# A change to a kernel

A Trainium2 kernel in raw Bass. Each change is traced through the code before it is run; then its result is given, and at the end why.

## The inputs

From the reference program:

~~~python
D_MODEL = 1024
BATCH = 1
SEQ = 256
DEPTH = 1
HEAD_DIM = 64
ATT_WIDTH = D_MODEL // 2
RWKV_WIDTH = D_MODEL - ATT_WIDTH
ATT_HEADS = ATT_WIDTH // HEAD_DIM
RWKV_HEADS = RWKV_WIDTH // HEAD_DIM
MIX_WIDTH = ATT_WIDTH + RWKV_WIDTH
DILATED_PATTERNS = ((128, 1), (512, 4), (2048, 16))
DECAY_LORA = 64
AAA_LORA = 64
GATE_LORA = 128
SHIFT_WIDTH = 3 * RWKV_WIDTH + DECAY_LORA + AAA_LORA + GATE_LORA
IN_WIDTH = 3 * ATT_WIDTH + SHIFT_WIDTH
PEER_N_KEYS = 128
PEER_N_EXPERTS = PEER_N_KEYS * PEER_N_KEYS
PEER_HEADS = 8
PEER_KEY_DIM = 256
PEER_TOPK = 16
PEER_TOKEN_BLOCK = 128
NORM_EPS = 1e-6
LNX_EPS = 64e-5
MASK_VALUE = -1e30
DEPTH_2 = 2
ROPE_THETA = 10000.0
GM_HEADS = D_MODEL // 2 // HEAD_DIM
GM_CHUNK = 128
NSA_HEADS = D_MODEL // 2 // HEAD_DIM
NSA_KV = NSA_HEADS // 4
NSA_HPG = NSA_HEADS // NSA_KV
CMP_LEN = 32
CMP_STRIDE = 16
SEL_BLOCK = 64
SEL_TOPN = 8
WINDOW = 512
Q_BLOCK = 128
POOL_WIDTH = D_MODEL // 2
POOL_WINDOWS = (2, 4, 8, 16)
S5_GROUP_CH = 16
def setup_inputs(seed=0):
    out = dict(first_inputs(seed))
    for name, value in second_inputs(seed + 1).items():
        if name != "x":
            out[name + "_2"] = value
    return out
def setup_inputs(seed=0):
    import zlib
    import numpy as np
    out = dict(_drawn_inputs(seed))
    spreads = {}
    factors = {'norm1_g': 2.911,
     'q_norm_g': 8.0,
     'k_norm_g': 8.0,
     'w_decay_up': 5.082,
     'k_k': 3.239,
     'lnx_g': 5.521,
     'lnx_b': 31.437,
     'norm2_g': 7.29}
    for name, (base, spread) in spreads.items():
        noise = np.random.default_rng([zlib.crc32(name.encode()), seed]).standard_normal(out[name].shape)
        drawn = base * np.exp(spread * noise) if base else spread * noise
        out[name] = __import__('jax').numpy.asarray(drawn.astype(out[name].dtype))
    for name, factor in factors.items():
        out[name] = (out[name] * factor).astype(out[name].dtype)
    return out
~~~

## The kernel

This version passes the check below. Parts that the changes do not touch are left out, as marked.

~~~python
from collections import namedtuple
from contextlib import ExitStack, contextmanager
import numpy as np
import concourse.bass as bass
from concourse import mybir
F32 = mybir.dt.float32
F32R = mybir.dt.float32r
U32 = mybir.dt.uint32
ACT = mybir.ActivationFunctionType
ALU = mybir.AluOpType
AXX = mybir.AxisListType.X
P = 128
# ... lines 13 to 16 left out
HD = 64
NH = 8
# ... lines 19 to 48 left out
HALF = P // 2
LEVELS = (2, 4, 8, 16, 32)
# ... lines 51 to 54 left out
def constant_matrices():
# ... lines 56 to 61 left out
    for x in range(2):
        mine = slice(x * HD, (x + 1) * HD)
# ... lines 64 to 73 left out
    for d in range(2):
# ... lines 75 to 77 left out
        mine = slice(d * HALF, (d + 1) * HALF)
        after = (j > i) if d == 0 else (j < i)
# ... lines 80 to 103 left out
def build(nc, A):
    with ExitStack() as ctx:
# ... lines 106 to 123 left out
        ps = ctx.enter_context(nc.psum_tensor("ps", [P, 8, 512], F32))
# ... lines 125 to 141 left out
        def stage(clear=()):
            mine, other = sets[stages[0] % 2], sets[1 - stages[0] % 2]
            again = stages[0] > 0
            stages[0] += 1
            with nc.Block() as block:
                if again:
                    @block.gpsimd
                    def _(pool):
                        pool.sem_clear(range(other[0].num, other[0].num + len(other)))
# ... lines 151 to 175 left out
        def product(out, tile, k, source, start, stop, turns=0, token_major=False, src=None):
# ... lines 177 to 179 left out
            for p, (a, b) in enumerate(((0, 0), (0, 1), (1, 0))):
                left, right = (source[b], w[a]) if token_major else (w[a], source[b])
                last = nc.tensor.matmul(out, left, right, start=(start and p == 0), stop=(stop and p == 2),
                                        skip_group_check=True)
            return last
        def product_both(out, tile, k, source, start, stop):
            n = split_no(tile) % PAIRS
            cols = slice(k * P, (k + 1) * P)
            nc.tensor.matmul(out, wh[:, n, cols], source.rearrange("p a t -> p (a t)"), start=start, stop=stop,
                             skip_group_check=True)
            return nc.tensor.matmul(out[:, 0:S], wl[:, n, cols], source[:, 0, :], start=False, stop=stop,
                                    skip_group_check=True)
        def split_high(act, src, gain, done):
            for k in range(KT):
                nc.scalar.activation(srch[:, k, :], src[:, k, :], ACT.Copy, scale=gain(k) if gain else 1.0
                                     ).then_inc(done, 1)
        def split_low(dve, src, gain, high_part, done):
            for k in range(KT):
                dve.wait_ge(high_part, k + 1)
                nc.vector.scalar_tensor_tensor(srcl[:, k, :], src[:, k, :], gain(k) if gain else 1.0,
                                               srch[:, k, :].bitcast(F32), ALU.mult, ALU.subtract).then_inc(done, 1)
# ... lines 201 to 204 left out
        def mean_square(pe, squared, summed, bank=7):
# ... lines 206 to 209 left out
        def sum_squares(pe, squared, begin, end):
            for k in range(begin, end):
                if squared:
                    pe.wait_ge(squared, k + 1)
                last = nc.tensor.matmul(ps[:, 7, 0:S], mat("ones"), sq[:, k, :], start=(k == 0), stop=(k == KT - 1),
                                        skip_group_check=True)
            return last
        def take_rstd(dve, summed, scaled, root, inverted, bank=7):
# ... lines 218 to 391 left out
        def projection(tmp, names, count, src, evacuate, tok_count=0, tok_evacuate=None, gain=None, copies=False, norm=None,
# ... lines 393 to 407 left out
                def bank(i):
# ... lines 409 to 421 left out
                def scalar(act):
# ... lines 423 to 455 left out
                    begin = tok_count
                    if not tok_count:
                        copy_low(0)
                        begin = 1
# ... lines 460 to 486 left out
                def tensor(pe):
# ... lines 488 to 491 left out
                    for i in range(tok_count):
# ... lines 493 to 495 left out
                        for k in range(KT // 2):
# ... lines 497 to 499 left out
                            for t in range(TT):
                                begins, ends = i % 2 == 0 and k == 0, i % 2 == 1 and k == KT // 2 - 1
# ... lines 502 to 516 left out
                    begin = tok_count
# ... lines 518 to 532 left out
                def vector(dve):
# ... lines 534 to 590 left out
                    begin = tok_count
                    if not tok_count:
                        out(0)
                        begin = 1
# ... lines 595 to 645 left out
        def feed_forward(tmp, names):
# ... lines 647 to 858 left out
            done, squares = counter(), [0]
# ... lines 860 to 961 left out
        def attention(pairs, out, tag, loads=None, given=None):
            NP = len(pairs)
            WIDE = max(sum(u["w"]) for u in pairs)
            ends = [p for p in range(NP) if p == NP - 1 or pairs[p + 1]["j"] != pairs[p]["j"]]
# ... lines 966 to 970 left out
            def blocks(u):
                at, found = 0, []
                for kt in range(len(u["v"][0])):
                    tokens = [t for t in range(TT) if u["w"][t] > kt * P]
# ... lines 975 to 977 left out
            with ExitStack() as tmp, stage() as (block, (scored, shifted, maxed, exped, probs_ready, turned, turned_back,
# ... lines 979 to 992 left out
                def _(pe):
# ... lines 994 to 1002 left out
                    def turn(p):
                        u = pairs[p]
                        pe.wait_ge(probs_ready, p + 1)
                        for x in range(2):
                            if p:
                                pe.wait_ge(turned_back, 2 * p - 1 + x)
                            for kt, tokens, n, at in blocks(u)[0]:
                                for m, t in enumerate(tokens):
                                    dst = ps[0:n, 4 + x, at + m * P:at + (m + 1) * P]
                                    begin = columns(u, t).start + kt * P
# ... lines 1013 to 1018 left out
                    def mix_in(p):
# ... lines 1020 to 1028 left out
                        for kt, tokens, n, at in blocks(u)[0]:
                            for x in range(2):
                                last = nc.tensor.matmul(ps[x * HD:(x + 1) * HD, 6 + group % 2, tokens[0] * P:S],
# ... lines 1032 to 1034 left out
                                                        skip_group_check=True)
# ... lines 1036 to 1044 left out
                def _(dve):
                    n = counter()
                    def shift(p):
# ... lines 1048 to 1064 left out
                        if small[p]:
                            dve.wait_ge(maxed, 2 * p + 2)
                            each = own.rearrange("p x (t n) -> p x t n", t=TT)
                            nc.vector.tensor_tensor(each, each, stat[:, p, 0].unsqueeze(3).broadcast_to(
# ... lines 1069 to 1071 left out
                    def weigh(p):
# ... lines 1073 to 1081 left out
                        if u.get("gate") is not None:
                            nc.vector.tensor_tensor(stat[:, p, 2], stat[:, p, 2], u["gate"], ALU.mult).then_inc(v, n.one())
                            settle()
                        if u["w"][0] == u["w"][1]:
                            each = own.rearrange("p x (t n) -> p x t n", t=TT)
                            nc.vector.tensor_tensor(each, each, stat[:, p, 2].unsqueeze(3).broadcast_to(
                                [P, 2, TT, u["w"][0]]), ALU.mult).then_inc(probs_ready, 1)
                        else:
                            for t in range(TT):
                                part = own[:, :, columns(u, t)]
                                nc.vector.tensor_tensor(part, part, stat[:, p, 2, :, t:t + 1].broadcast_to(
# ... lines 1093 to 1098 left out
                    def low_out(group):
                        low_of(pairs[ends[group]]["j"], ps[:, 6 + group % 2, 0:S])
                    for step in range(NP + 6):
# ... lines 1102 to 1105 left out
                        if given is not None:
                            if step < pairs[0]["j"]:
                                low_of(step, out[:, step, :])
                            if step >= 5 and step - 5 in ends:
                                low_out(ends.index(step - 5))
                @block.scalar
                def _(act):
# ... lines 1113 to 1134 left out
                    def copy_out(group):
                        act.wait_ge(mixed, ends[group] + 1)
                        if given is not None:
                            nc.scalar.activation(srch[:, pairs[ends[group]]["j"], :], ps[:, 6 + group % 2, 0:S], ACT.Copy
                                                 ).then_inc(handed_high, 1)
                            return
                        nc.scalar.activation(out[:, pairs[ends[group]]["j"], :], ps[:, 6 + group % 2, 0:S], ACT.Copy
                                             ).then_inc(out_copied, 1)
                    if given is not None:
                        for k in range(pairs[0]["j"]):
                            nc.scalar.activation(srch[:, k, :], out[:, k, :], ACT.Copy).then_inc(handed_high, 1)
                    for step in range(NP + 4):
# ... lines 1147 to 1150 left out
                        if step >= 4 and step - 4 in ends:
                            copy_out(ends.index(step - 4))
# ... lines 1153 to 1156 left out
        alpha, beta, kappa, rho = (sb(n, [P, 2, 4, S], where=wkv) for n in ("alpha", "beta", "kappa", "rho"))
# ... lines 1158 to 1162 left out
        def late_slot(i):
            slot = i % LATE_RING
            if i >= ADA_LATE - LATE_MORE:
                return rho[:, i - (ADA_LATE - LATE_MORE)].rearrange("p a t -> p (a t)")
            return (alpha, beta, kappa)[slot // 2][:, slot % 2].rearrange("p a t -> p (a t)")
# ... lines 1168 to 1180 left out
        bias = sb("bias", [P, NH, TT, S], where=attn)
        def load_bias(sp):
            sp.dma_start(mats[:, 1:, :], A["mats"][:, 1:, :]).then_inc(mats_in, 16)
            sp.dma_start(lora, A["lora_up"]).then_inc(lora_in, 16)
            for h in range(NH):
# ... lines 1186 to 1193 left out
        with ExitStack() as tmp, stage() as (block, (squared, summed, scaled, root, inverted, spread, c0_ready, c_ready,
# ... lines 1195 to 1202 left out
            def shifted(i):
                return rho[:, i // 4, i % 4, :] if i < 8 else shift_rest[:, i - 8, :]
            @block.sync
            def _(sp):
                for i in range(LATE_W_IN + LATE_RING, LATE_PREP):
                    late_load(sp, i)
                sp.wait_ge(table_in, 16 * NH)
# ... lines 1210 to 1254 left out
            def _(dve):
# ... lines 1256 to 1260 left out
                nc.vector.tensor_copy(c_wide[:, :, 0:1], cs[:, :].unsqueeze(2)).then_inc(c_ready, 1)
# ... lines 1262 to 1282 left out
                for b, name in enumerate(("q_norm_g", "k_norm_g")):
                    cols = slice(1024 * b, 1024 * b + 1024)
# ... lines 1285 to 1307 left out
        v_tok = vtok
# ... lines 1309 to 1315 left out
        ends = sb("ends", [P, 2, 4, 2], where=feat)
        with stage() as (block, (squashed, g_squashed, raised_w, raised_a, sig_w, sig_a, v, omka_ready, sq_ready, summed,
                                 kk_ready, kk_root, kk_inverted, spread, kk_scaled, kd_in, kb_ready, cum_done, exps,
                                 carry_in, late_copied, late_turned, mod_in, gated, g_done, bonus_sum, v_turned, v_copied,
                                 made, bk_turned, ends_in, *_)):
            DECAY = float(np.exp(-0.5))
# ... lines 1322 to 1335 left out
            def _(pe):
# ... lines 1337 to 1340 left out
                def decay_bias(d, c):
                    nc.tensor.matmul(ps[:, W_BANK[d] + c, :], mat("ones")[0:1, :],
                                     decay_row[0:1, 2 * d:2 * d + 2, :].rearrange(flat), start=True, stop=False,
                                     skip_group_check=True)
                def decay_product(d, c):
                    nc.tensor.matmul(ps[:, W_BANK[d] + c, :], zT[0:64, 20, c * P:(c + 1) * P], lora[0:64, d, :],
                                     start=False, stop=True, skip_group_check=True).then_inc(raised_w, 1)
# ... lines 1348 to 1353 left out
                def turn_chunk(bank, src, c):
                    for j in range(4):
                        last = nc.tensor.transpose(ps[:, bank, j * P:(j + 1) * P], src[:, j, c * P:(c + 1) * P],
# ... lines 1357 to 1384 left out
                for n, j in enumerate((0, 2, 1, 3)):
# ... lines 1386 to 1403 left out
                pe.wait_ge(g_done, 1)
# ... lines 1405 to 1409 left out
                for n, (d, i) in enumerate(jobs):
# ... lines 1411 to 1416 left out
                    turn_chunk(JOB_BANK[n], (beta, kappa)[i][:, d], d).then_inc(bk_turned, 1)
            @block.scalar
            def _(act):
# ... lines 1420 to 1437 left out
                for d in range(2):
                    own, other, sign = (upto, before, DECAY) if d == 0 else (before, upto, -DECAY)
# ... lines 1440 to 1443 left out
                    nc.scalar.activation(chunks(rho[:, d]), own, ACT.Exp, scale=-sign).then_inc(exps, 1)
                    nc.scalar.activation(chunks(alpha[:, d]), other, ACT.Exp, scale=-sign if d == 0 else DECAY
                                         ).then_inc(exps, 1)
                    nc.scalar.activation(ends[:, d], ps[:, CUM_BANK:CUM_BANK + 4, P - 1:3 * P + 1:2 * P + 1], ACT.Copy
# ... lines 1448 to 1451 left out
                nc.scalar.activation(gT[:, :, :].rearrange(flat), both, ACT.Copy).then_inc(g_done, 1)
                act.wait_ge(carry_in, 2)
                nc.scalar.activation(carry[:, :, :], carry[:, :, :], ACT.Exp, scale=-DECAY)
                for c in range(TT):
                    act.wait_ge(v_turned, c + 1)
                    nc.scalar.activation(v_tok[:, c, :], ps[:, (0, 7)[c], :], ACT.Copy).then_inc(v_copied, 1)
                for n, (d, i) in enumerate(jobs):
# ... lines 1459 to 1461 left out
            def _(dve):
                n = counter()
                def carry_over(d):
                    dve.wait_ge(ends_in, d + 1)
                    nc.vector.tensor_tensor(carry[:, d, :], ends[:, d, :, 0], ends[:, d, :, 1], ALU.subtract
                                            ).then_inc(carry_in, 1)
                def scaled_by_decay(d):
# ... lines 1469 to 1471 left out
                    nc.vector.tensor_tensor(beta[:, d], beta[:, d], inv2[:, d], ALU.mult).then_inc(made, 1)
                    dve.wait_ge(exps, 3 * d + 2)
                    nc.vector.tensor_tensor(rho[:, d], rho[:, d], rT, ALU.mult)
                    dve.wait_ge(exps, 3 * d + 3)
                    nc.vector.tensor_tensor(alpha[:, d], alpha[:, d], kk[:, :, :], ALU.mult)
# ... lines 1477 to 1501 left out
                dve.wait_ge(spread, 4)
                nc.vector.tensor_tensor(kk[:, :, :].rearrange(flat), kk[:, :, :].rearrange(flat), both, ALU.mult
                                        ).then_inc(kk_scaled, 1)
                dve.wait_ge(late_used, ADA_LATE)
                dve.wait_ge(kk_scaled, 1)
                for d in range(2):
                    nc.vector.tensor_tensor(beta[:, d], kk[:, :, :], aa[:, d], ALU.mult).then_inc(v, n.one())
                scaled_by_decay(0)
                dve.wait_ge(late_turned, 1)
                late_mod(3).then_inc(mod_in, 1)
                scaled_by_decay(1)
                for d in range(2):
                    carry_over(d)
                dve.wait_ge(mod_in, 1)
                nc.vector.scalar_tensor_tensor(gs[:, 1, :], mod[:, 32:40], 1.0, vec_all("norm2_g"), ALU.add, ALU.mult)
                dve.wait_ge(bonus_sum, 2)
                nc.vector.tensor_tensor(bonus[:, :, :].rearrange(flat), both, vT.rearrange(flat), ALU.mult)
        feat.close()
        states = [sb(f"state{d}", [P, NH, HD], where=solve) for d in range(2)]
        cross = sb("cross", [P, NH, HALF], where=solve)
        Y, Lm = ([sb(f"{n}{d}", [P, NH, HALF], where=solve) for d in range(2)] for n in ("prod", "lower"))
        def full(tensor, at):
            return tensor[:, at:at + 4, :].rearrange("p a (b t) -> p (a b) t", t=P)
        def halved(tensor, at):
            return tensor[:, at:at + 2, :].rearrange("p a (b t) -> p (a b) t", t=HALF)
        MT, N1 = [full(hT, 0), full(sq, 0)], [full(hT, 4), full(sq, 4)]
        N2 = [full(zT, 0), full(zT, 8)]
        LT, X, XT = [halved(zT, 4), halved(zT, 12)], [halved(zT, 6), halved(zT, 14)], [halved(mix, 4), halved(mix, 6)]
        G, SA = LT, X
        heads = "p h t -> p (h t)"
        def half_mat(name, d, part=slice(0, P)):
            return mats[part, MAT[name], d * HALF:(d + 1) * HALF]
        def every_head(m, n=NH):
            return m.unsqueeze(1).broadcast_to([m.shape[0], n, m.shape[1]])
        def place_of(h):
            return h % 2 * 4 + h // 2
        def rows(h):
            return slice(HD * (h % 2), HD * (h % 2) + HD)
        def half_rows(b):
            return slice(HALF * b, HALF * b + HALF)
        for first_chunk in (True, False):
            chunk = [0, 1] if first_chunk else [1, 0]
            cols = [slice(c * P, c * P + P) for c in chunk]
            with stage() as (block, (lt_done, x0_done, extra_done, w, *each)):
                (lt_ready, cross_ready, level_in, x_ready, xt_ready, y_done, y_copied, x_done, xt_done, masked, g_done,
                 early_ready, u_done, sa_ready, late_done, late_ready, y_ready, state_ready,
                 x0_masked) = (each[2 * i:2 * i + 2] for i in range(19))
                xt_masked = each[38:40]
                Y_BANK, X_BANK, XT_BANK, G_BANK = ((b, 4 + b) for b in range(4))
                LAST = len(LEVELS) - 1
                def bank_heads(d, b, n=HALF):
# ... lines 1553 to 1565 stand in the diff
                        if turn:
                            for d in range(2):
                                pe.wait_ge(masked[d], turn)
                        for j in range(4):
                            for d in range(2):
                                r = rows(q ^ d)
# ... lines 1572 to 1600 stand in the diff
                            if lv == 0:
# ... lines 1602 to 1656 stand in the diff
                                hv = slice(h * HD, (h + 1) * HD)
                                dst = ps[rows(h), XT_BANK[d], h // 2 * HD:(h // 2 + 1) * HD]
                                nc.tensor.matmul(dst, bk_tok[:, d, 0, hv], SA[d][:, place_of(h), :], start=True, stop=False)
                                last = nc.tensor.matmul(dst, bk_tok[:, d, 1, hv], v_tok[:, chunk[d], hv], start=False,
                                                        stop=True)
                            last.then_inc(state_ready[d], 1)
                @block.scalar
                def _(act):
                    for d in range(2):
                        early, late = half_rows(d), half_rows(1 - d)
                        act.wait_ge(lt_done, d + 1)
                        for b in range(2):
                            r = half_rows(b)
                            nc.scalar.activation(LT[d][r, :, :],
                                                 ps[r, 4 * d:4 * d + 2, :].rearrange("p b (h t) -> p (b h) t", t=P)[:, :, r],
                                                 ACT.Copy).then_inc(lt_ready[d], 1)
                        nc.scalar.activation(cross[early, :, :],
                                             ps[early, 4 * d:4 * d + 2, :].rearrange("p b (h t) -> p (b h) t", t=P)[:, :, late],
                                             ACT.Copy).then_inc(cross_ready[d], 1)
                    for lv in range(len(LEVELS)):
                        for d in range(2):
                            act.wait_ge(y_done[d], lv + 1)
                            if lv:
# ... lines 1680 to 1693 stand in the diff
                        return nc.gpsimd.tensor_tensor(Lm[d][:, :, :], LT[d][:, :, :], every_head(half_mat(f"half_level{b}", d)),
                                                       ALU.mult)
                    for d in range(2):
                        pool.wait_ge(lt_ready[d], 2)
                        lower(d, LEVELS[0]).then_inc(level_in[d], 1)
                    for lv in range(1, len(LEVELS)):
                        for d in range(2):
                            pool.wait_ge(y_done[d], lv)
                            lower(d, LEVELS[lv]).then_inc(level_in[d], 1)
                @block.vector
                def _(dve):
                    def mask_extra(lv, q):
                        dst, mask = ((MT, "strict"), (N1, "upto"), (N2, "upto"))[lv]
                        dve.wait_ge(extra_done, 2 * lv + q + 1)
                        for d in range(2):
                            at = 4 * (q ^ d)
                            nc.vector.tensor_tensor(dst[d][:, at:at + 4, :],
                                                    ps[:, G_BANK[d], :].rearrange("p (h t) -> p h t", t=P),
                                                    every_head(mat(f"{mask}{d}"), 4), ALU.mult).then_inc(masked[d], 1)
                    if first_chunk:
                        for d in range(2):
                            for odd in range(2):
                                nc.vector.memset(states[d][rows(1 - odd), 4 * odd:4 * odd + 4, :], 0.0)
                    for d in range(2):
                        dve.wait_ge(x0_done, d + 1)
                        for q in range(2):
                            nc.vector.tensor_tensor(X[d][:, 4 * q:4 * q + 4, :],
                                                    ps[:, 4 * d + 2 + q, 0:4 * HALF].rearrange("p (h t) -> p h t", t=HALF),
                                                    every_head(half_mat("half_row", d), 4), ALU.mult
                                                    ).then_inc(x0_masked[d], 1)
# ... lines 1724 to 1732 stand in the diff
                                                ALU.subtract).then_inc(xt_ready[d], 1)
                    for lv in range(len(LEVELS)):
                        if lv < 3:
                            mask_extra(lv, 0)
                        for d in range(2):
                            for matrix, bank, done, ready in ((X, 1, x_done, x_ready), (XT, 2, xt_done, xt_ready)):
                                if matrix is X and lv == LAST:
                                    continue
                                dve.wait_ge(done[d], lv + 1)
                                dve.wait_ge(ready[d], lv + 1)
                                nc.vector.tensor_tensor(matrix[d][:, :, :], matrix[d][:, :, :], bank_heads(d, bank),
                                                        ALU.subtract).then_inc(ready[d], 1)
                        if lv < 3:
                            mask_extra(lv, 1)
                    for turn in range(2):
                        for d in range(2):
                            r = half_rows(d ^ turn)
                            dve.wait_ge(u_done[d], turn + 1)
                            nc.vector.tensor_scalar(SA[d][r, :, :].rearrange(heads), ps[r, Y_BANK[d], :], -1.0, None,
                                                    ALU.mult).then_inc(sa_ready[d], 1)
                    for d in range(2):
                        dve.wait_ge(y_ready[d], 1)
                        mine = ysum[:, chunk[d], :].rearrange("p (j q e) -> p q j e", q=2, e=HD)
                        new = ps[:, X_BANK[d], :].rearrange("p (q j e) -> p q j e", q=2, e=HD)
                        if first_chunk:
                            nc.vector.tensor_copy(mine, new)
                        else:
                            nc.vector.tensor_tensor(mine, mine, new, ALU.add)
                    if first_chunk:
                        for d in range(2):
                            dve.wait_ge(state_ready[d], 1)
                            for odd in range(2):
                                nc.vector.tensor_tensor(states[d][rows(odd), 4 * odd:4 * odd + 4, :],
                                                        ps[rows(odd), XT_BANK[d], 0:4 * HD].rearrange("p (j e) -> p j e", e=HD),
                                                        carry[rows(odd), d, :].unsqueeze(2).broadcast_to([HD, 4, HD]),
                                                        ALU.mult)
        solve.close()
        with ExitStack() as tmp, stage() as (block, (v, centred, squared, root, normed, turned, root_in, *_)):
            st = sb("st", [P, 2, 16], where=tmp)
            y = ysum[:, :, :].rearrange("p c (h e) -> p (c h) e", e=HD)
            ysq = sq[:, 0:4, :].rearrange("p a t -> p (a t)").rearrange("p (h e) -> p h e", e=HD)
            @block.scalar
            def _(act):
                act.wait_ge(centred, 1)
                nc.scalar.activation(ysq, y, ACT.Square).then_inc(squared, 1)
                act.wait_ge(root_in, 1)
                nc.scalar.activation(st[:, 1, :], st[:, 1, :], ACT.Sqrt).then_inc(root, 1)
            @block.vector
            def _(dve):
                n = counter()
                nc.vector.tensor_reduce(st[:, 0, :], y, AXX, ALU.add).then_inc(v, n.one())
# ... lines 1784 to 1786 left out
                nc.vector.tensor_tensor(y, y, st[:, 0, :].unsqueeze(2).broadcast_to([P, 16, HD]),
# ... lines 1788 to 1796 left out
                nc.vector.tensor_tensor(y, y, st[:, 1, :].unsqueeze(2).broadcast_to([P, 16, HD]),
# ... lines 1798 to 1826 left out
        best = sb("best", [P, TT, NH, TOPK], where=peer)
        digits = sb("digits", [P, TOPK], where=peer)
        scores = [free[:, :, :].rearrange("p k t -> p (k t)").rearrange("p (s h n) -> p s h n", s=2, h=NH)
# ... lines 1830 to 1832 left out
        HEADS = TT * NH
# ... lines 1834 to 1836 left out
        late = [sem(f"late{i}") for i in range(18)]
        tmp_even = ExitStack()
        with ExitStack() as tmp, stage() as (block, (counted, exp_in, exped, gates_done, dotted, gelued, weighed,
# ... lines 1840 to 1851 left out
            row = sb("row", [P, ROWS, 2 * D], where=tmp)
# ... lines 1853 to 1880 left out
            cmp_gate = sb("cmp_gate", [P, TT, NH], where=nsa)
# ... lines 1882 to 1887 left out
            ws = sb("ws", [P, NH, P], where=gates_in)
            gb = sb("gb", [P, 4, P], where=gates_in)
            even_in = sem("even_in")
            def load_even(sp):
                for dst, name in ((ws[:, :, :], "gm_w"), (gb[:, :, :], "gm_b"), (cos[:, :], "cos"), (sin[:, :], "sin"),
# ... lines 1893 to 1895 left out
                    sp.dma_start(dst, A[name]).then_inc(even_in, 16)
            every = iter(others + late)
# ... lines 1898 to 1902 left out
            def ahead_of(head):
                return head + 3 if head else NH
# ... lines 1905 to 1925 left out
            def _(pool):
                nc.gpsimd.iota(digits[:, :], [[1, TOPK]], base=0, channel_multiplier=0,
                               allow_small_or_imprecise_dtypes=True).then_inc(counted, 1)
# ... lines 1929 to 1941 left out
            def _(pe):
                def query(i):
# ... lines 1944 to 1947 left out
                    def constants():
# ... lines 1949 to 1952 left out
                        for k in range(KT):
                            cols = slice(k * P, (k + 1) * P)
                            nc.tensor.matmul(const_columns(i), wh[:, n, cols], shifts[:, k, :], start=(k == 0),
                                             stop=False, skip_group_check=True)
                            last = nc.tensor.matmul(const_columns(i), wl[:, n, cols], shifts[:, k, :], start=False,
                                                    stop=(k == KT - 1), skip_group_check=True)
# ... lines 1959 to 2002 left out
                def turn(t):
                    pe.wait_ge(query_out, T_QUERY)
                    pe.wait_ge(score_copied, 2 * NH)
# ... lines 2006 to 2010 left out
                for s in range(TT * SLOTS):
# ... lines 2012 to 2015 left out
                    for half in range(2):
                        last = nc.tensor.matmul(y_part(t, half), diag[:, s % DIAGS, :],
                                                row[:, s % ROWS, D + half * 512:D + (half + 1) * 512],
                                                start=(slot == 0), stop=(slot == SLOTS - 1), skip_group_check=True)
# ... lines 2020 to 2031 left out
                    if ahead < NH:
# ... lines 2033 to 2044 left out
            def _(act):
                def gate_exp(head):
                    t, cols = head // NH, slice(head % NH * TOPK, (head % NH + 1) * TOPK)
                    act.wait_ge(exp_in, head + 1)
                    nc.scalar.activation(gates[:, t, cols], best[:, t, head % NH, :], ACT.Exp,
# ... lines 2050 to 2069 left out
                def half_source(t, k):
                    cols = slice(t * P, (t + 1) * P)
# ... lines 2072 to 2105 left out
                for s in range(TT * SLOTS):
# ... lines 2107 to 2132 left out
                    if ahead < NH:
# ... lines 2134 to 2149 left out
            def _(dve):
                n = counter()
                def choose(head, meanwhile):
                    t, h = head // NH, head % NH
# ... lines 2154 to 2158 left out
                    def top16(units):
                        for u, (values, out, places) in enumerate(units):
                            settle(u)
                            nc.vector.max(out[:, 0:8], values).then_inc(chosen, n.one())
                        for values, out, places in units:
                            settle(len(units) - 1)
                            nc.vector.max_index(places[:, 0:8], out[:, 0:8], values).then_inc(chosen, n.one())
                        for values, out, places in units:
                            settle(len(units) - 1)
                            nc.vector.match_replace(values, out[:, 0:8], values, -3e38).then_inc(chosen, n.one())
                        for values, out, places in units:
                            settle(len(units) - 1)
                            nc.vector.max(out[:, 8:16], values).then_inc(chosen, n.one())
                        for values, out, places in units:
                            settle(len(units) - 1)
                            nc.vector.max_index(places[:, 8:16], out[:, 8:16], values).then_inc(chosen, n.one())
                    if head:
                        dve.wait_ge(picked, head)
                    if head < NH:
# ... lines 2178 to 2180 left out
                    nc.vector.tensor_tensor(sums[:, :, :], top[:, 0].unsqueeze(2).broadcast_to(four),
                                            top[:, 1].unsqueeze(1).broadcast_to(four), ALU.add).then_inc(chosen, n.one())
# ... lines 2183 to 2194 left out
                    for half in range(2):
                        settle(1)
                        nc.vector.tensor_tensor(hot[:, half], digits[:, :].unsqueeze(1).broadcast_to(four),
                                                halff[:, half].unsqueeze(2).broadcast_to(four), ALU.is_equal
                                                ).then_inc(chosen, n.one())
                    for half in range(2):
                        settle(1)
                        nc.vector.tensor_tensor(hot[:, half], hot[:, half], atf[:, half].unsqueeze(1).broadcast_to(four),
# ... lines 2203 to 2209 left out
                def finish_gates(head):
                    t, cols = head // NH, slice(head % NH * TOPK, (head % NH + 1) * TOPK)
# ... lines 2212 to 2279 left out
                dve.wait_ge(counted, 1)
# ... lines 2281 to 2333 left out
        with ExitStack() as tmp, stage(late) as (block, (gelu_u, gelu_v, root_in, root, v, normed, w_masked, gated, sig, rotated,
# ... lines 2335 to 2395 left out
            def _(dve):
# ... lines 2397 to 2400 left out
                for kv in range(2):
                    for part in range(2):
                        src = ez[:, 8 + kv, 16 * part:16 * part + 16 * NC_CMP].rearrange("p (n l) -> p l n", l=16)
                        nc.vector.tensor_tensor(blocks[:, kv, 16 * part:16 * part + 16, :], src,
                                                pe_cmp[:, kv, 16 * part:16 * part + 16].unsqueeze(2)
                                                .broadcast_to([P, 16, NC_CMP]), ALU.add).then_inc(pooled, 1)
# ... lines 2407 to 2432 left out
                nc.vector.tensor_tensor(turned_qk[:, :, :], ps[:, 0:3, :].rearrange("p b (c t) -> p (b c) t", t=S),
                                        sin[:, :].unsqueeze(1).broadcast_to([P, 6, S]), ALU.mult).then_inc(v, n.one())
# ... lines 2435 to 2505 left out
        def double(pool, size, parts, until, first):
# ... lines 2507 to 2510 left out
            for part in range(parts):
                of = slice(part * each, (part + 1) * each)
# ... lines 2513 to 2607 left out
        def odd_mixer(tmp, names, came, ffn_written, decay_rows, b_views, work):
# ... lines 2609 to 2645 left out
            def tensor(pe):
# ... lines 2647 to 2685 left out
                def read_out(g):
# ... lines 2687 to 2691 left out
                    for n, (b, part, ready, count) in enumerate(terms):
                        pe.wait_ge(ready, count)
# ... lines 2694 to 2696 left out
                        for i in range(4):
                            last = nc.tensor.matmul(ps[quarter(i), 4 + g, 1:PAIRED], s5_cl[:, part, 4 * g + i, :],
                                                    b[:, i, 0:PAIRED - 1], start=False, stop=(n == 3),
                                                    skip_group_check=True)
                    last.then_inc(out_ready, 1)
                def pool_of(pair):
                    pe.wait_ge(tok_out, pair + 1)
                    for g in (2 * pair, 2 * pair + 1):
                        chans = slice(g * P, (g + 1) * P)
                        bank = pool_bank(g)
                        nc.tensor.matmul(bank[:, 0:P], ozt[:, 0, chans], band[:, g, 0:P], start=True, stop=True,
                                         skip_group_check=True)
                        nc.tensor.matmul(bank[:, P:S], ozt[:, 1, chans], band[:, g, P:S], start=True, stop=False,
                                         skip_group_check=True)
# ... lines 2711 to 2823 left out
            def vector(dve):
# ... lines 2825 to 2828 left out
                def evacuate_tok(pair):
                    dve.wait_ge(tiles_used, split_no(first + FEATURES + 2 * pair + 1) + 1)
                    tt(ozt[:, :, pair * S:(pair + 1) * S], tok_bank(pair).rearrange("p (t f) -> p t f", t=TT),
                       rstd_two[:, :].unsqueeze(2).broadcast_to([P, TT, S]), ALU.mult).then_inc(tok_out, 1)
# ... lines 2833 to 2853 left out
                def add(g):
                    dve.wait_ge(multiplied, 4 * g + 4)
                    tt(a1, a1, a2, ALU.add).then_inc(added, 1)
                    tt(a3, a3, a4, ALU.subtract).then_inc(added, 1)
# ... lines 2858 to 3083 left out
    first = (np.arange(P) < HALF).astype(np.float32)[:, None]
# ... lines 3085 to 3143 left out
~~~

## The check

Each version is built for the chip and then run in the instruction-level simulator with its race detector on. The run must end, and the outputs must be finite and agree with the reference within bounds. A version can fail by a data race, a semaphore race, a deadlock, NaN or inf, wrong values, a read of memory that it has not written, or a refusal by the build. The simulator fills memory that was never written with NaN and refuses most reads of bytes that still belong to an earlier tile. The race detector takes semaphore waits and drains, with what follows from them, as order. Queue order serves between TensorE's matmuls and transposes, except in the row-tile case below; on another engine it does not order a compute instruction's write after an earlier compute instruction's read, whatever the distance. It also counts as data races, when nothing orders them, two engines on one PSUM bank and 32-partition quadrant, reads included; two matmuls from different row tiles of one tiling mode into one bank and quadrant; and two Pool instructions in which different Q7 cores both read or both write the same 16 partitions, the cores being counted from each operand's start partition. A wait on an engine's compute instruction covers its earlier compute instructions. Most reads of SBUF or PSUM bytes last written under another tensor's name are refused, padding included.

## Change 1, to the kernel above

~~~diff
--- before.py
+++ after.py
@@ -1553,13 +1553,24 @@
                     return ps[:, 4 * d + b, 0:NH * HALF].rearrange("p (h t) -> p h t", t=n)
                 @block.tensor
                 def _(pe):
-                    def blocks_of(d, bank, left, right, counted):
+                    def block(d, bank, to, left, right, of, at):
+                        return nc.tensor.matmul(ps[half_rows(to), bank, at * HALF:(at + 1) * HALF],
+                                                left[half_rows(of), at, :], right[half_rows(of), at, :], start=True,
+                                                stop=True)
+                    def lower_product(d):
                         for at in range(NH):
                             for b in range(2):
-                                r = half_rows(b)
-                                last = nc.tensor.matmul(ps[r, bank, at * HALF:(at + 1) * HALF], left[r, at, :],
-                                                        right[r, at, :], start=True, stop=True)
-                        last.then_inc(counted, 1)
+                                last = block(d, Y_BANK[d], 1 - b, Lm[d], X[d], b, at)
+                        last.then_inc(y_done[d], 1)
+                    def inverse_products(d, last_level):
+                        for at in range(NH):
+                            for b in range(2):
+                                if not last_level:
+                                    x_last = block(d, X_BANK[d], b, XT[d], Y[d], 1 - b, at)
+                                last = block(d, XT_BANK[d], 1 - b, Y[d], XT[d], 1 - b, at)
+                            if at == NH - 1 and not last_level:
+                                x_last.then_inc(x_done[d], 1)
+                        last.then_inc(xt_done[d], 1)
                     def extra(lv, q):
                         left, right = ((kappa, alpha), (beta, rho), (kappa, rho))[lv]
                         turn = 2 * lv + q
@@ -1572,29 +1583,50 @@
                                 last = nc.tensor.matmul(ps[:, G_BANK[d], j * P:(j + 1) * P], left[r, d, j, cols[d]],
                                                         right[r, d, j, cols[d]], start=True, stop=True)
                         last.then_inc(extra_done, 1)
-                    def with_state(d, bank, left, matrix, ends):
+                    def of_states(bank, left, swapped):
+                        for d in range(2):
+                            both_heads = states[d][:, :, :].rearrange("p (q j) e -> p j q e", q=2)
+                            for j in range(4):
+                                for b in range(2) if swapped else (None,):
+                                    r = slice(0, P) if b is None else half_rows(1 - b)
+                                    tokens = cols[d] if b is None else slice(cols[d].start + b * HALF,
+                                                                             cols[d].start + (b + 1) * HALF)
+                                    nc.tensor.matmul(ps[r, bank[d], :].rearrange("p (q j e) -> p j q e", q=2, e=HD)[:, j],
+                                                     left[:, d, j, tokens], both_heads[:, j], start=(j == 0), stop=False,
+                                                     skip_group_check=True)
+                    def triangles(bank, matrix, right, begun, swapped, ends):
+                        def put(d, h, of, t, begin):
+                            at = place_of(h)
+                            return nc.tensor.matmul(ps[half_rows(1 - t if swapped else t), bank[d], at * HD:(at + 1) * HD],
+                                                    matrix[d][of, at, t * HALF:(t + 1) * HALF], right(d, h)[of], start=begin,
+                                                    stop=ends, skip_group_check=True)
                         for h in range(NH):
-                            at = place_of(h)
-                            dst = ps[:, bank, at * HD:(at + 1) * HD]
-                            if not first_chunk:
-                                nc.tensor.matmul(dst, left[:, d, h // 2, cols[d]], states[d][:, at, :],
-                                                 start=(h == 0), stop=False, skip_group_check=True)
-                            last = nc.tensor.matmul(dst, matrix[d][:, at, :], v_tok[:, chunk[d], h * HD:(h + 1) * HD],
-                                                    start=(h == 0 and first_chunk), stop=ends, skip_group_check=True)
-                        return last
+                            begin = h == 0 and not begun
+                            put(0, h, slice(0, P), 1, begin)
+                            put(1, h, slice(0, P), 0, begin)
+                            first = put(0, h, half_rows(0), 0, begin)
+                            second = put(1, h, half_rows(1), 1, begin)
+                        return first, second
+                    def values(d, h):
+                        return v_tok[:, chunk[d], h * HD:(h + 1) * HD]
+                    def with_states(bank, left, matrix, swapped):
+                        if not first_chunk:
+                            of_states(bank, left, swapped)
+                        return triangles(bank, matrix, values, not first_chunk, swapped, False)
                     for d in range(2):
                         for h in range(NH):
                             last = nc.tensor.matmul(ps[:, 4 * d + h % 2, h // 2 * P:h // 2 * P + P],
                                                     beta[rows(h), d, h // 2, cols[d]],
                                                     alpha[rows(h), d, h // 2, cols[d]], start=True, stop=True)
                         last.then_inc(lt_done, 1)
-                        for h in range(NH):
-                            for b in range(2):
-                                mine = slice(chunk[d] * P + b * HALF, chunk[d] * P + (b + 1) * HALF)
-                                last = nc.tensor.matmul(
-                                    ps[half_rows(b), 4 * d + 2 + h % 2, h // 2 * HALF:(h // 2 + 1) * HALF],
-                                    alpha[rows(h), d, h // 2, mine], beta[rows(h), d, h // 2, mine], start=True,
-                                    stop=True)
+                        for j in range(4):
+                            for n, (left, right) in enumerate(((alpha, beta), (beta, alpha))):
+                                for h in (2 * j, 2 * j + 1):
+                                    for b in range(2):
+                                        mine = slice(chunk[d] * P + b * HALF, chunk[d] * P + (b + 1) * HALF)
+                                        last = nc.tensor.matmul(
+                                            ps[half_rows(b ^ n), 4 * d + 2 + h % 2, (4 * n + j) * HALF:(4 * n + j + 1) * HALF],
+                                            left[rows(h), d, j, mine], right[rows(h), d, j, mine], start=True, stop=True)
                         last.then_inc(x0_done, 1)
                     for lv in range(len(LEVELS)):
                         for d in range(2):
@@ -1602,55 +1634,53 @@
                                 pe.wait_ge(cross_ready[d], 1)
                             pe.wait_ge(level_in[d], lv + 1)
                             pe.wait_ge(x_ready[d], lv + 1)
-                            blocks_of(d, Y_BANK[d], Lm[d], X[d], y_done[d])
+                            lower_product(d)
                             if lv == 0 and d == 0:
                                 for e in range(2):
                                     pe.wait_ge(x0_masked[e], 2)
+                                    pe.wait_ge(xt_masked[e], 1)
                                 extra(0, 0)
                         if lv in (1, 2):
                             extra(lv, 0)
                         elif lv == 3:
                             for d in range(2):
                                 pe.wait_ge(masked[d], 6)
-                                with_state(d, G_BANK[d], alpha, MT, False).then_inc(g_done[d], 1)
+                            for last, done in zip(with_states(G_BANK, alpha, MT, True), g_done):
+                                last.then_inc(done, 1)
                         elif lv == LAST:
-                            for d in range(2):
-                                with_state(d, X_BANK[d], rho, N2, False)
+                            with_states(X_BANK, rho, N2, False)
                         for d in range(2):
                             pe.wait_ge(y_copied[d], lv + 1)
                             pe.wait_ge(xt_ready[d], lv + 1)
-                            if lv < LAST:
-                                blocks_of(d, X_BANK[d], XT[d], Y[d], x_done[d])
-                            blocks_of(d, XT_BANK[d], Y[d], XT[d], xt_done[d])
+                            inverse_products(d, lv == LAST)
                         if lv < 3:
                             extra(lv, 1)
                     for b, turn in ((0, 0), (1, 1)):
                         for d in range(2):
-                            r = half_rows(d ^ b)
+                            r, other = half_rows(d ^ b), half_rows(1 - (d ^ b))
                             if turn == 0:
                                 pe.wait_ge(xt_ready[d], len(LEVELS) + 1)
                                 pe.wait_ge(early_ready[d], 1)
                             else:
                                 pe.wait_ge(late_ready[d], 1)
                             for at in range(NH):
-                                last = nc.tensor.matmul(ps[r, Y_BANK[d], at * HALF:(at + 1) * HALF], XT[d][r, at, :],
-                                                        G[d][r, at, :], start=True, stop=True)
+                                last = nc.tensor.matmul(ps[r, Y_BANK[d], at * HALF:(at + 1) * HALF], XT[d][other, at, :],
+                                                        G[d][other, at, :], start=True, stop=True)
                             last.then_inc(u_done[d], 1)
                         if turn == 0:
                             for d in range(2):
-                                early, late = half_rows(d), half_rows(1 - d)
+                                early = half_rows(d)
                                 pe.wait_ge(sa_ready[d], 1)
                                 for at in range(NH):
-                                    last = nc.tensor.matmul(ps[late, G_BANK[d], at * HALF:(at + 1) * HALF],
+                                    last = nc.tensor.matmul(ps[early, G_BANK[d], at * HALF:(at + 1) * HALF],
                                                             cross[early, at, :], SA[d][early, at, :], start=False,
                                                             stop=True, skip_group_check=True)
                                 last.then_inc(late_done[d], 1)
                     for d in range(2):
                         pe.wait_ge(sa_ready[d], 2)
-                        for at in range(NH):
-                            last = nc.tensor.matmul(ps[:, X_BANK[d], at * HD:(at + 1) * HD], N1[d][:, at, :],
-                                                    SA[d][:, at, :], start=False, stop=True, skip_group_check=True)
-                        last.then_inc(y_ready[d], 1)
+                    for last, ready in zip(triangles(X_BANK, N1, lambda d, h: SA[d][:, place_of(h), :], True, False, True),
+                                           y_ready):
+                        last.then_inc(ready, 1)
                     if first_chunk:
                         for d in range(2):
                             for h in range(NH):
@@ -1680,14 +1710,16 @@
                                 act.wait_ge(xt_done[d], lv)
                             nc.scalar.activation(Y[d][:, :, :], bank_heads(d, 0), ACT.Copy).then_inc(y_copied[d], 1)
                     for d in range(2):
-                        early = half_rows(d)
+                        early_at = half_rows(1 - d)
                         act.wait_ge(g_done[d], 1)
                         act.wait_ge(level_in[d], len(LEVELS))
-                        nc.scalar.activation(G[d][early, :, :], bank_heads(d, 3)[early], ACT.Copy).then_inc(early_ready[d], 1)
+                        nc.scalar.activation(G[d][early_at, :, :], bank_heads(d, 3)[early_at], ACT.Copy
+                                             ).then_inc(early_ready[d], 1)
                     for d in range(2):
-                        late = half_rows(1 - d)
+                        late_at = half_rows(d)
                         act.wait_ge(late_done[d], 1)
-                        nc.scalar.activation(G[d][late, :, :], bank_heads(d, 3)[late], ACT.Copy).then_inc(late_ready[d], 1)
+                        nc.scalar.activation(G[d][late_at, :, :], bank_heads(d, 3)[late_at], ACT.Copy
+                                             ).then_inc(late_ready[d], 1)
                 @block.gpsimd
                 def _(pool):
                     def lower(d, b):
@@ -1724,9 +1756,11 @@
                         dve.wait_ge(x0_masked[d], 2)
                         nc.vector.tensor_tensor(X[d][:, :, :], every_head(half_mat("half_ident", d)), X[d][:, :, :],
                                                 ALU.subtract).then_inc(x_ready[d], 1)
-                        dve.wait_ge(lt_ready[d], 2)
-                        nc.vector.tensor_tensor(XT[d][:, :, :], LT[d][:, :, :], every_head(half_mat("half_level1", d)),
-                                                ALU.mult).then_inc(xt_masked[d], 1)
+                        nc.vector.tensor_tensor(XT[d][:, :, :].rearrange("p (q h) t -> p q h t", q=2),
+                                                ps[:, 4 * d + 2:4 * d + 4, 4 * HALF:8 * HALF].rearrange(
+                                                    "p q (h t) -> p q h t", t=HALF),
+                                                half_mat("half_level1", d).unsqueeze(1).unsqueeze(1).broadcast_to(
+                                                    [P, 2, 4, HALF]), ALU.mult).then_inc(xt_masked[d], 1)
                     for d in range(2):
                         dve.wait_ge(xt_masked[d], 1)
                         nc.vector.tensor_tensor(XT[d][:, :, :], every_head(half_mat("half_ident", d)), XT[d][:, :, :],
~~~

### Trace

1. The hunks.
- H1: `blocks_of` becomes `block`, `lower_product`, `inverse_products`. Operand rows (`of`) and output rows (`to`) are now separate. Banks: Y_BANK=(0,4), X_BANK=(1,5), XT_BANK=(2,6), G_BANK=(3,7). Semaphores y_done, x_done, xt_done.
- H2: `with_state` becomes `of_states`, `triangles`, `with_states`. The x0 loop adds beta·alpha products into columns 256:512 of banks 4d+2, 4d+3.
- H3: new call sites, a new PE wait on `xt_masked[e]`, u products read `other` rows, cross products write `early` rows of G_BANK, N1 products go through `triangles`.
- H4: ScalarE G copies swap halves (`early_at`, `late_at`).
- H5: VectorE builds XT from PSUM banks 4d+2:4d+4; `dve.wait_ge(lt_ready[d], 2)` goes.

2. Layout. HALF=64, HD=64, NH=8. In x0, n=1 writes block b to half 1-b, so XT is held swapped; X is not. `lower_product` reads rows b of Lm and X and writes Y to half 1-b, so Y is swapped. The X update reads XT, Y at rows 1-b (block b) and writes half b. The XT update reads rows 1-b and writes half 1-b. The u products read `XT[d][other]`, `G[d][other]`, block r, and write r. G comes with swapped=True; the early block d sits at half 1-d, matching `early_at`; the late block sits at half d, matching `ps[early, G_BANK[d]]` and `late_at`. The layout agrees throughout. The contents of `half_level1` per half are left out.

3. x0 loop, row tiles. Row tile is `rows(h)`, bank 4d+2+h%2. For d=0, j=0: h=0 rows 0:64 into bank 2, h=1 rows 64:128 into bank 3, for both n. Each bank has one row tile. The lt products use banks 4d, 4d+1. Columns: n=1, j=3 gives 448:512, inside the bank. x0_done still counts 1 per d.

4. `lower_product`. b=0: rows 0:64 into partitions 64:128; b=1: rows 64:128 into partitions 0:64, bank 0 or 4. Two row tiles, disjoint quadrants, which the Trainium skill, "PSUM — Partial Sum Buffer", measures as the unit of collision. Could it meet the opposite row tile from earlier? At lv=0 bank 0 held lt products from rows 0:64 over all partitions. The wait `cross_ready[d]` follows ScalarE's `lt_done` wait at d+1, so those are complete. At later levels the mapping in bank Y is the same each time.

5. `inverse_products`. X bank: half b always from row tile 1-b. XT bank: half 1-b from row tile 1-b. Within each bank a quadrant sees one row tile. At lv=0, bank 1 held lt products (rows 64:128) and bank 2 x0 products (rows 0:64, both halves); waits on x_ready and xt_ready follow `lt_done` and `x0_done`, so both are done. Counts: x_done increments at lv 0..3, total 4; VectorE skips X at LAST=4. xt_done totals 5. `x_last` at at=7, b=1 is the last X write, and MATMULs complete in program order on TensorE.

6. Mid-call release of x_done. VectorE then reads bank 1 and writes `X[d]` while one XT matmul may remain. That matmul reads Y, XT and writes bank 2; no overlap. The XT update waits xt_done, on the last matmul of all.

7. H5 read. It follows `dve.wait_ge(x0_done, d + 1)`, which covers both n. ScalarE at that time reads banks 4d, 4d+1 only, and PE's x0 for d=1 writes banks 6, 7. Shapes are [128,2,4,64] on all three operands, one PSUM input. Who overwrites those banks next? `extra(0, 0)` writes banks 3 and 7, and the new `pe.wait_ge(xt_masked[e], 1)` for both e covers the reads. Bank 2 and 6 are rewritten after xt_ready. Both d loops of the first VectorE block precede xt_masked[0] in program order as printed; x0_done at 2 needs no PE wait, so no cycle forms.

8. The dropped lt_ready wait. XT lives in `mix`; VectorE no longer reads LT. XT's previous readers sit in the earlier stage. GpSimd keeps its own `lt_ready` wait.

9. `triangles` for G, first chunk, lv=3. h=0, begin=True, swapped. d=0, bank 3: full K=128, t=1 into partitions 0:64; rows 0:64, t=0 into partitions 64:128. d=1, bank 7: full, t=0 into 64:128; rows 64:128, t=1 into 0:64. Each half gets exactly one start=True at h=0, which clears the bits for its quadrants; h=1..7 write fresh columns and overwrite. All 512 columns of both halves are written. The skipped half needs M[late s, early t]=0, which is what the strict mask gives when the early half is d, as the cross step already assumes.

10. Earlier writes in banks 3, 7 came from the x0 products and from `extra`, the latter from both row tiles. `masked[d]` at 6 for both d follows `extra_done` at 6, so they are complete and read out. g_done[0] rides `first` at h=7, the last bank-3 write; g_done[1] rides `second`.

11. Second chunk, `of_states` swapped. j=0: b=0 start=True into 64:128, b=1 start=True into 0:64, columns q·256+0:64. j=1..3 overwrite cleared columns. Column of (q,j) is (4q+j)·64, equal to `place_of(h)`. N=128, K=128. `triangles` then has begun=True and accumulates. States were written in the first stage, zero halves by the memset.

12. X bank at lv=LAST. `with_states(X_BANK, rho, N2, False)` runs after both `x_ready[d]` waits at 5? The wait is `x_ready[d], lv + 1` = 5: one initial increment plus four updates, so VectorE's last read of banks 1, 5 is done. First chunk: bank 1 half 64:128 full K, half 0:64 from rows 0:64, each started at h=0. N2 is ready through masked at 6.

13. Cross products. d=0: rows 0:64 into `ps[0:64, 3]`, start=False onto bits set by step 9; it accumulates the late block. d=1: rows 64:128 into `ps[64:128, 7]`. ScalarE read the other half, 64:128 of bank 3, and early_ready was waited first. These follow g_done through early_ready, so no row-tile overlap remains.

14. u products. Turn 0, d=0: rows 64:128 into `ps[0:64, 0]`; turn 1: rows 0:64 into `ps[64:128, 0]`. Same mapping as `lower_product`. ScalarE's last Y read is covered by y_copied at 5. VectorE reads turn 0's half before sa_ready 1, and turn 1 writes the other quadrants.

15. Final `triangles` with N1. Both sa_ready waits at 2 now precede it. Bank 1 half 0:64 again from rows 0:64, accumulating; bank 5 half 64:128 from rows 64:128. One tiled row group per quadrant. The state products that follow write banks 2, 6 with K=128, after xt_ready at 6. y_ready rides the last write of each bank.

16. Legality. Output starts are 0 or 64, lhsT and rhs share their start partition in every call, matching the tile-position rule of the Trainium skill, "TensorE: Matmul & The Clock Gate". The strided [2,64] output of `of_states` stays in one bank. No new SBUF.

17. Weighing. No race, count error or unwritten read follows from the printed lines. The riskiest new access is the VectorE read of columns 256:512 of banks 3 and 7, closed by `pe.wait_ge(xt_masked[e], 1)`; next comes opposite row tiles sharing a bank, kept apart by quadrant in steps 4, 5, 14. The unprinted mask constants remain unverified. The forecast is a pass.

Verdict before the run: it passes the check (chance of passing: 80 in 100).

### Result

The version passed the check. It also gave the right result on a Trainium2 chip.

## Why change 1 passed

A near version failed with a data race:

~~~text
PsumBankConflict: PSUM bank conflict (core 0): PE WRITE(ps) and the earlier PE WRITE(ps) both use PSUM bank 7, partitions 64-95, and nothing orders them: the earlier instruction is PE instruction #1160 and engine PE is only synchronized with PE instructions through #1106. PSUM collision: two Tensor Engine matmuls from different row tiles (stationary operands at SBUF partitions 64 and 0, tiling mode 64x64) write the same PSUM bank quadrant (partitions 64-127 and 64-127) without ordering. The PE array runs different row tiles of one tiling mode concurrently; on trn2 this is NRT error 1004 (PSUM_COLLISION) at 4 or more fp32 columns per matmul and silently wrong sums at 1-2 columns.
[cut]
~~~

From that version to this one:

~~~diff
--- before.py
+++ after.py
@@ -1596,21 +1596,15 @@
                                                      skip_group_check=True)
                     def triangles(bank, matrix, right, begun, swapped, ends):
-                        begun = {(d, t) for d in range(2) for t in range(2)} if begun else set()
-                        def put(d, h, s, t):
+                        def put(d, h, of, t, begin):
                             at = place_of(h)
-                            last = nc.tensor.matmul(ps[half_rows(1 - t if swapped else t), bank[d], at * HD:(at + 1) * HD],
-                                                    matrix[d][half_rows(s), at, t * HALF:(t + 1) * HALF],
-                                                    right(d, h)[half_rows(s)], start=((d, t) not in begun), stop=ends,
-                                                    skip_group_check=True)
-                            begun.add((d, t))
-                            return last
+                            return nc.tensor.matmul(ps[half_rows(1 - t if swapped else t), bank[d], at * HD:(at + 1) * HD],
+                                                    matrix[d][of, at, t * HALF:(t + 1) * HALF], right(d, h)[of], start=begin,
+                                                    stop=ends, skip_group_check=True)
                         for h in range(NH):
-                            put(1, h, 1, 0)
-                            put(0, h, 0, 0)
-                            put(0, h, 1, 1)
-                        for h in range(NH):
-                            put(1, h, 0, 0)
-                            second = put(1, h, 1, 1)
-                            first = put(0, h, 0, 1)
+                            begin = h == 0 and not begun
+                            put(0, h, slice(0, P), 1, begin)
+                            put(1, h, slice(0, P), 0, begin)
+                            first = put(0, h, half_rows(0), 0, begin)
+                            second = put(1, h, half_rows(1), 1, begin)
                         return first, second
                     def values(d, h):
~~~

The easiest place to break was `triangles`, where one head's triangular product is cut into halves inside one PSUM bank. The deciding rule comes from the message, and the Trainium skill, "PSUM — Partial Sum Buffer", agrees: two matmuls from different row tiles of one tiling mode must not write one bank and quadrant unordered, and TensorE queue order does not order them.

An output half that needs both operand halves now takes one K=128 matmul: `put(0, h, slice(0, P), 1, begin)` and `put(1, h, slice(0, P), 0, begin)`. The other half takes one 64-row tile, so within `triangles` each quadrant of banks 3, 7, 1 and 5 sees at most one 64x64 row tile.

The near version split that contraction. With `swapped` true, d=1 and t=0 write `half_rows(1)` of `G_BANK[1]`, bank 7, partitions 64:128. `put(1, h, 1, 0)` writes there from rows 64:128 and `put(1, h, 0, 0)` from rows 0:64. That matches the message: bank 7, partitions 64-127 twice, stationary operands at 64 and 0, tiling mode 64x64. The distance agrees as well: the waits on `masked[d]` at 6 cover TensorE through the last matmul of `extra(2, 1)`, 32 matmuls of `lower_product` follow, and `put(1, h, 1, 0)` at h=7 is the 22nd matmul of the first loop, 54 in all, as from #1106 to #1160. Placing them in separate loops over `h` added distance but no semaphore. The message gives error 1004 on trn2 from 4 columns up; these write 64. The near version on a chip: not run. The present version gave the right result there.

The trace in hindsight. One sentence of step 7 is false: `xt_masked[0]` is incremented inside the d=0 pass of the loop that begins with `dve.wait_ge(x0_done, d + 1)`, before the d=1 pass, not after both. Its conclusion stands, because `x0_done` reaches 2 without any wait on TensorE, so no cycle forms. Steps 9 and 15 decided it: they set out one K=128 matmul and one 64-row tile on separate halves of each bank, the arrangement the near version lacked. Step 17 ranked the VectorE read closed by `pe.wait_ge(xt_masked[e], 1)` first and listed steps 4, 5 and 14 for row tiles, omitting `triangles`, where the near version failed. Steps 2, 9, 12 and 15 rested on left-out mask constants: `half_level1` on the swapped XT, and the zero half under `strict` and `upto`. The right values in the simulator and on the chip settle both for these inputs.

To carry over. When matmuls are recut into 64-row tiles that share a PSUM bank, list for each bank and quadrant the operand start partitions of every write that no semaphore wait or drain yet covers. Two row tiles of one tiling mode on one bank and quadrant count as a race unless a semaphore wait or an explicit drain orders them, however far apart they stand in the TensorE queue.
